# A change to a kernel

A Trainium2 kernel in raw Bass. Each change is traced through the code before it is run; then its result is given, and at the end why.

## The inputs

From the reference program:

~~~python
D_MODEL = 1024
BATCH = 1
SEQ = 256
DEPTH = 1
HEAD_DIM = 64
H_SB = 6
H_MOBA = 5
H_DSA = 5
W_SB = H_SB * HEAD_DIM
W_MOBA = H_MOBA * HEAD_DIM
W_DSA = H_DSA * HEAD_DIM
MOBA_BLOCK = 256
MOBA_TOPK = 3
MOBA_Q_CHUNK = 64
DSA_TOPK_MAX = 256
IDX_HEADS = 8
IDX_DIM = 64
Q_BLOCK = 128
D_FF = -(-8 * D_MODEL // (3 * 256)) * 256
N_BRANCH = 3
D_IN = 3 * W_SB + 3 * W_MOBA + 3 * W_DSA + IDX_HEADS * IDX_DIM + IDX_DIM + IDX_HEADS + N_BRANCH * D_MODEL
RMS_EPS = 1e-6
NEG_BIG = -1e30
ALIBI_HEADS = H_MOBA + H_DSA
kernel_name = "hybrid_sb_moba_dsa_adaln_sandwich"
_drawn_inputs = setup_inputs
def setup_inputs(seed: int = 0) -> dict:
    key = jax.random.key(seed)
    ks = jax.random.split(key, 16)
    nrm = lambda k, shape, s: jax.random.normal(k, shape, jnp.float32) * s
    L, D = DEPTH, D_MODEL
    return {
        "x": nrm(ks[0], (BATCH, SEQ, D), 1.0),
        "c": nrm(ks[1], (BATCH, D), 1.0),
        "w_ada": nrm(ks[2], (L, D, 6 * D), 0.5 * D ** -0.5),
        "b_ada": nrm(ks[3], (L, 6 * D), 0.01),
        "g_pre_mix": 1.0 + nrm(ks[4], (L, D), 0.02),
        "g_post_mix": 1.0 + nrm(ks[5], (L, D), 0.02),
        "w_in": nrm(ks[6], (L, D, D_IN), D ** -0.5),
        "b_gate": nrm(ks[7], (L, N_BRANCH * D), 0.01),
        "w_proj_sb": nrm(ks[8], (L, W_SB, D), W_SB ** -0.5),
        "w_proj_moba": nrm(ks[9], (L, W_MOBA, D), W_MOBA ** -0.5),
        "w_proj_dsa": nrm(ks[10], (L, W_DSA, D), W_DSA ** -0.5),
        "w_o": nrm(ks[11], (L, D, D), D ** -0.5),
        "g_pre_ffn": 1.0 + nrm(ks[12], (L, D), 0.02),
        "g_post_ffn": 1.0 + nrm(ks[13], (L, D), 0.02),
        "w_up": nrm(ks[14], (L, D, 2 * D_FF), D ** -0.5),
        "w_down": nrm(ks[15], (L, D_FF, D), D_FF ** -0.5),
    }
def setup_inputs(seed=0):
    import zlib
    import numpy as np
    out = dict(_drawn_inputs(seed))
    spreads = {}
    factors = {'b_ada': 2.875,
     'g_pre_mix': 2.873,
     'g_post_mix': 8.0,
     'b_gate': 21.505,
     'g_pre_ffn': 22.579,
     'g_post_ffn': 33.176}
    for name, (base, spread) in spreads.items():
        noise = np.random.default_rng([zlib.crc32(name.encode()), seed]).standard_normal(out[name].shape)
        drawn = base * np.exp(spread * noise) if base else spread * noise
        out[name] = __import__('jax').numpy.asarray(drawn.astype(out[name].dtype))
    for name, factor in factors.items():
        out[name] = (out[name] * factor).astype(out[name].dtype)
    return out
~~~

## The kernel

This version passes the check below. Parts that the changes do not touch are left out, as marked.

~~~python
from contextlib import ExitStack
import concourse.bass as bass
from concourse import mybir
F32 = mybir.dt.float32
F32R = mybir.dt.float32r
ALU = mybir.AluOpType
ACT = mybir.ActivationFunctionType
AX_X = mybir.AxisListType.X
P = 128
D = 1024
KC = D // P
S = 256
TT = S // P
HD = 64
# ... lines 15 to 19 left out
SCALE = HD ** -0.5
MASKED = -1e30
TAKEN = -3e38
LOWEST = -3.4e38
SLOPES = [2.0 ** (-8.0 * (i + 1) / (H_MB + H_DS)) for i in range(H_MB + H_DS)]
CAUSAL = 3 * P
BANK = 512
# ... lines 27 to 29 left out
T_QIX, T_KIX, T_QMB, T_KMB, T_QSB, T_KSB, T_QDS, T_KDS = 0, 4, 5, 8, 11, 14, 17, 20
V_MB, V_SB, V_DS = 0, W_MB, W_MB + W_SB
GATE_BLOCKS = 3 * D // BANK
MIX_BLOCKS = [(O_KIX, HD + H_IX), (O_QIX, W_IX), (O_QMB, W_MB - HD), (O_KMB - HD, HD + W_MB), (O_VMB, W_MB),
# ... lines 34 to 37 left out
PROJ_COLS = 256
N_PROJ = D // PROJ_COLS
B_PROJ = N_MIX
B_WO = B_PROJ + N_PROJ
B_FFN = B_WO + 2
FSTEP = 2 * P
N_FFN = FF // FSTEP
FIRST_BLOCK, FIRST_UNIT = 4, 10
# ... lines 46 to 49 left out
    def features(b, tile, cols, base=0):
# ... lines 51 to 73 left out
UNITS = mix_units()
# ... lines 75 to 143 left out
VEC_GATE, VEC_ADA, VEC_PRE_MIX, VEC_POST_MIX, VEC_PRE_FFN, VEC_POST_FFN, VEC_END = (
    0, 3 * KC, 9 * KC, 10 * KC, 11 * KC, 12 * KC, 13 * KC)
SIGMOID_FROM = max(EXP_AT) + 3
# ... lines 147 to 160 left out
def decoder_layer(nc, x, c, w_ada, b_ada, g_pre_mix, g_post_mix, w_in, b_gate, w_proj_sb,
                  w_proj_moba, w_proj_dsa, w_o, g_pre_ffn, g_post_ffn, w_up, w_down, out):
    ctx = ExitStack()
    with ctx:
        def sb(name, shape, dt=F32, scope=ctx):
            return scope.enter_context(nc.sbuf_tensor(name, shape, dt))
        def sem(name):
            return ctx.enter_context(nc.semaphore(name))
        raw = [sb(f"raw{i}", [P, KC * BANK]) for i in range(2)]
        whi = [sb(f"whi{i}", [P, KC * BANK], F32R) for i in range(2)]
        wlo = [sb(f"wlo{i}", [P, KC * BANK], F32R) for i in range(2)]
        xt = sb("xt", [P, TT, D])
        hcut = sb("hcut", [P, KC, 2, S], F32R)
        hhi, hlo = hcut[:, :, 0, :], hcut[:, :, 1, :]
        xn = sb("xn", [P, TT, D])
        hx = xn[:, :, :].rearrange("p t (k n) -> p t k n", n=P)
        ada_part = [xn[:, t, :] for t in range(TT)]
        diag = [xn[:, t, D - P:D] for t in range(TT)]
        gpart, gsum = [xn[:, t, :] for t in range(TT)]
        h32 = xn[:, :, :].rearrange("p t (k n) -> p (t k) n", n=S)
        ident = sb("ident", [P, P])
        ccol = sb("ccol", [P, KC])
# ... lines 183 to 188 stand in the diff
        var, root_, rinv = (sb(name, [P, 8]) for name in ("var", "root", "rinv"))
        warm = sb("warm", [P, 1])
        grow = [None, sb("grow1", [KC, P])]
        ones = sb("ones", [P, P], F32R)
        qscale = sb("qscale", [P, 6])
        mix = ExitStack()
        v = sb("v", [P, TT, D], scope=mix)
# ... lines 196 to 199 left out
        acc = sb("acc", [P, 2 * D], scope=mix)
        mrow = sb("mrow", [P, BANK], scope=mix)
# ... lines 202 to 207 left out
        vecs = sb("vecs", [P, VEC_END], scope=mix)
        score = sb("score", [P, CAUSAL], scope=mix)
        work = sb("work", [P, CAUSAL], scope=mix)
        wixt = work[0:HD + H_IX, 0:S]
        top8 = sb("top8", [P, TT, 8], scope=mix)
        bufa = [sb(f"bufa{i}", [P, CAUSAL], scope=mix) for i in range(2)]
# ... lines 214 to 219 stand in the diff
        gp = [[b[:, 0:S] for b in bufs] for bufs in ((bufa[0], bufa[1], bufp[0]), (bufp[1], buft[0], buft[1]))]
        mix.close()
        early = ExitStack()
        sb("early_pad", [P, (TT + 3 * KC // 4 + N_OCH // 4) * D + (N_OCH % 4 + FULL_OCH) * S], scope=early)
        wo_early = sb("wo_early", [P, 2, D], F32R, scope=early)
        early.close()
        start = ExitStack()
        ada = sb("ada", [P, KC, 2, BANK], scope=start)
# ... lines 228 to 230 left out
        gb = [None] + [sb(f"gb{g}", [P, D], scope=ffn) for g in (1, 2)]
        draw = [sb(f"draw{i}", [P, 2, D], scope=ffn) for i in range(2)]
        dhi = [sb(f"dhi{i}", [P, 2, D], F32R, scope=ffn) for i in range(2)]
        dlo = [sb(f"dlo{i}", [P, 2, D], F32R, scope=ffn) for i in range(2)]
# ... lines 235 to 237 left out
        flo = [sb(f"flo{i}", [P, 2, S], F32R, scope=ffn) for i in range(2)]
        ffn.close()
        psum = ctx.enter_context(nc.psum_tensor("psum", [P, 8, BANK], F32))
        bank = [psum[:, i, :] for i in range(8)]
        B_UNIT, B_Z, B_T, B_O, B_ADA = 0, 2, 4, 6, 7
# ... lines 243 to 249 stand in the diff
        x_raw_turned, root_ready, root_turned, rootrow_ready = (sem("x_raw_turned"), sem("root_ready"), sem("root_turned"),
                                                                sem("rootrow_ready"))
        row_kept, mod_turned, tmp_ready, chunk_hi, chunk_lo, chunk_done = (
            sem("row_kept"), sem("mod_turned"), sem("tmp_ready"), sem("chunk_hi"), sem("chunk_lo"), sem("chunk_done"))
        wo_in = [sem(f"wo_in{k}") for k in range(KC)]
# ... lines 255 to 260 left out
        w_hi, w_lo = sem("w_hi"), sem("w_lo")
        units = sem("units")
        unit_read = sem("unit_read")
        gemv = sem("gemv")
# ... lines 265 to 268 left out
        act_step, dve_step = sem("act_step"), sem("dve_step")
# ... lines 270 to 277 left out
        vec_in, vec_turned, vec_ready = sem("vec_in"), sem("vec_turned"), sem("vec_ready")
# ... lines 279 to 282 left out
        ln_ready, sp_ready, sp_masked, sums, a_ready, a_masked = (sem("ln_ready"), sem("sp_ready"), sem("sp_masked"),
                                                                 sem("sums"), sem("a_ready"), sem("a_masked"))
# ... lines 285 to 294 left out
        ada_dram = w_ada.rearrange("l (p k) n -> p (l k) n", k=KC)
# ... lines 296 to 309 left out
        def first_place(u):
            return bank[u // 2][:, S * (u % 2):S * (u % 2 + 1)]
        def mod_columns(half):
            return bank[6 + half][:, 0:KC].rearrange("p (c a) -> p a c", a=2)
        def block_view(buf, b):
# ... lines 315 to 319 left out
            if b < B_FFN:
                return buf[:, :].rearrange("p (k n) -> p k n", n=D)
            return buf[:, :].rearrange("p (k n) -> p k n", n=BANK)
        def block_parts(b):
            every = slice(None)
            if b == 1:
                return [(P, every, slice(P * q, P * (q + 1))) for q in range(4)]
            if b < N_MIX or b >= B_FFN:
                return [(P, slice(2 * q, 2 * q + 2), every) for q in range(4)]
            if b < B_WO:
                return [(P, slice(0, 3), every), (P, slice(3, 5), every), (P, slice(5, FULL_OCH), every),
                        (P, slice(FULL_OCH, N_OCH), every)]
            return [(P, slice(q, q + 1), every) for q in range(4)]
        gain_dram = nc.dram_tensor("gains", (3, D), F32).ap()
        GAIN_COLUMNS = [None, slice(0, KC), slice(KC, 2 * KC)]
# ... lines 335 to 337 left out
            return block_view(whi[(B_WO + half) % 2], B_WO)[:, kk, :]
        def hold(b):
            return BLOCK_DONE[b - 2] if b >= 2 else 0
        @block.sync
        def _(sp):
# ... lines 343 to 355 stand in the diff
                    sp.wait_ge(w_lo, 2 * (k - 2))
                view = chunk_view(raw, None, k)
                sp.dma_start(view[:, 0:Q_COLS], in_dram[:, k, O_QIX:O_QIX + Q_COLS]).then_inc(chunk_in[k], 16)
                heads = in_dram[:, k, O_QMB:O_QMB + 2 * W_MB].rearrange("p (a n) -> p a n", a=2)
                pairs, last = view[:, Q_COLS:CHUNK_COLS - P], view[:, CHUNK_COLS - P:CHUNK_COLS]
                sp.dma_start(pairs.rearrange("p (a n) -> p a n", a=2), heads[:, :, 0:W_MB - HD]).then_inc(chunk_in[k], 16)
                sp.dma_start(last.rearrange("p (a n) -> p a n", a=2), heads[:, :, W_MB - HD:W_MB]).then_inc(chunk_in[k], 16)
            def load(b):
                dst, arrived = raw[b % 2], raw_in[b % 2]
                if b < FIRST_BLOCK + 2:
                    sp.wait_ge(w_hi, (6, 2 * KC)[b - FIRST_BLOCK])
                    sp.wait_ge(w_lo, (6, 2 * KC)[b - FIRST_BLOCK])
                else:
                    sp.wait_ge(w_hi, 4 * (b - 1))
                    sp.wait_ge(w_lo, 4 * (b - 1))
                if b < N_MIX:
                    c0, n = MIX_BLOCKS[b]
                    if b in KEY_BLOCKS:
                        view = block_view(dst, b)
                        sp.dma_start(view[:, :, 0:n - HD], in_dram[:, :, c0 + HD:c0 + n]).then_inc(arrived, 16)
                        sp.dma_start(view[:, :, n - HD:n], in_dram[:, :, c0:c0 + HD]).then_inc(arrived, 16)
                    else:
                        sp.dma_start(block_view(dst, b), in_dram[:, :, c0:c0 + n]).then_inc(arrived, 16)
                elif b < B_WO:
                    c0 = PROJ_COLS * (b - B_PROJ)
                    view = block_view(dst, b)
                    cols = slice(c0, c0 + PROJ_COLS)
                    for w, k0, n, last in ((w_proj_sb, 0, 3, None), (w_proj_moba, 3, 2, 7), (w_proj_dsa, 5, 2, 8)):
                        sp.dma_start(view[:, k0:k0 + n, :],
                                     w[0, 0:n * P, cols].rearrange("(k p) n -> p k n", p=P)).then_inc(arrived, 16)
                        if last is not None:
                            for p0 in (0, HD):
                                sp.dma_start(view[p0:p0 + HD, last, :], w[0, n * P:n * P + HD, cols]).then_inc(arrived, 16)
                else:
# ... lines 390 to 398 stand in the diff
            def load_step(i, slot, first, third=False):
                view = block_view(raw[slot], B_FFN).rearrange("p k (a n) -> p k a n", a=2)
                if first:
                    sp.wait_ge(w_hi, 4 * (B_WO + 1 + i))
                    sp.wait_ge(w_lo, 4 * (B_WO + 1 + i))
                elif third:
                    sp.wait_ge(up_done, 4)
                else:
                    sp.wait_ge(up_hi, 4 * (i - 2))
                    sp.wait_ge(up_lo, 4 * (i - 2))
                for a in range(2):
                    sp.dma_start(view[:, :, a, :], up_dram[:, :, bass.ds(i * FSTEP + FF * a, FSTEP)]).then_inc(raw_in[slot], 16)
                if first:
                    sp.wait_ge(units, BLOCK_DONE[B_WO - 1])
                    sp.wait_ge(merged, KC)
                else:
                    sp.wait_ge(d_hi, i - 1)
                    sp.wait_ge(d_lo, i - 1)
                sp.dma_start(draw[slot][:, :, :], down_dram[:, bass.ds(2 * i, 2), :]).then_inc(down_in[slot], 16)
# ... lines 418 to 420 left out
            with sp.Fori(3, N_FFN - 1, 2) as i:
                load_step(i, 0, False)
                load_step(i + 1, 1, False)
            for t in range(TT):
                for n in range(2):
                    cols = slice(BANK * n, BANK * (n + 1))
                    sp.wait_ge(x_new, 4 + 2 * t + n + 1)
                    sp.dma_start(out_dram[:, t, cols], xt[:, t, cols]).then_inc(stored, 16)
            sp.wait_ge(stored, 16 * 2 * TT)
        @block.gpsimd
        def _(pool):
            pool.memset(ident[:, :], 0.0).then_inc(consts, 1)
            pool.wait_ge(consts, 1)
            pool.affine_select(out=ident[:, :], in_=ident[:, :], compare_op=ALU.not_equal, fill=1.0,
                               base=0, pattern=[[-1, P]], channel_multiplier=1).then_inc(ident_ready, 1)
            pool.memset(tri[:, :], -1.0).then_inc(consts, 1)
            pool.memset(neg1[:, :], -1.0).then_inc(consts, 1)
            pool.iota(bufa[0][:, 0:P].bitcast(mybir.dt.int32), pattern=[[1, P]], base=0, channel_multiplier=-1).then_inc(consts, 1)
            pool.iota(bufa[0][:, P:CAUSAL].bitcast(mybir.dt.int32), pattern=[[1, 2 * P]], base=-P, channel_multiplier=-1).then_inc(consts, 1)
            pool.wait_ge(consts, 5)
            pool.affine_select(out=tri[:, :], in_=tri[:, :], compare_op=ALU.is_ge, fill=0.0,
                               base=0, pattern=[[-1, P]], channel_multiplier=1).then_inc(consts, 1)
            pool.tensor_copy(dist[:, :], bufa[0][:, :].bitcast(mybir.dt.int32)).then_inc(consts, 1)
            pool.wait_ge(consts, 7)
            for c0 in (0, 2 * P):
                pool.affine_select(out=dist[:, c0:c0 + P], in_=dist[:, c0:c0 + P], compare_op=ALU.is_ge, fill=MASKED,
                                   base=0, pattern=[[-1, P]], channel_multiplier=1).then_inc(consts, 1)
            def load_part(n):
# ... lines 449 to 453 left out
                c0 = D * (2 * g + a)
# ... lines 455 to 463 left out
            for u in range(FIRST_UNIT, N_UNITS):
                if u == max(LOGIT_PAIR_AT):
                    pool.wait_ge(score_added, TT * H_IX)
                    for c0 in (0, 2 * P):
                        pool.affine_select(out=score[:, c0:c0 + P], in_=score[:, c0:c0 + P], compare_op=ALU.is_ge, fill=MASKED,
                                           base=0, pattern=[[-1, P]], channel_multiplier=1).then_inc(score_masked, 1)
                if u in SECOND_AT and SECOND_AT[u] in SB_NO:
# ... lines 471 to 473 left out
                    for c0 in (0, 2 * P):
                        pool.affine_select(out=buft[n % 2][:, c0:c0 + P], in_=buft[n % 2][:, c0:c0 + P], compare_op=ALU.is_gt, fill=0.0,
                                           base=0, pattern=[[1, P]], channel_multiplier=-1).then_inc(a_masked, 1)
# ... lines 477 to 514 left out
        def _(act):
            steps = [0]
            def then(ins):
                steps[0] += 1
                ins.then_inc(act_step, 1)
                act.wait_ge(act_step, steps[0])
            def cut_hi(b, q):
# ... lines 522 to 527 left out
                p, chunks, cols = block_parts(b)[q]
# ... lines 529 to 544 left out
            def modulate(t):
                act.wait_ge(x_turned, 2 * t + 1)
                act.wait_ge(col_ready, 3)
                for c in range(4):
                    ins = act.activation(hx[:, t, c, :], bank[B_TURNED[t]][:, P * c:P * (c + 1)], ACT.Identity,
                                         bias=col[1][:, 8 + c:9 + c], scale=col[2][:, c:c + 1])
                ins.then_inc(h_act, 1)
            def cut_h(t):
                tokens = slice(P * t, P * (t + 1))
                for half, ready in enumerate((h_act, h_dve)):
                    act.wait_ge(ready, t + 1)
                    act.activation(hhi[:, 4 * half:4 * half + 4, tokens], hx[:, t, 4 * half:4 * half + 4, :],
                                   ACT.Copy).then_inc(h_hi, 1)
            def keep_gain(g):
                act.wait_ge(gain_turned, g)
                act.activation(grow[g][:, :], bank[B_ADA][0:KC, 0:P], ACT.Copy).then_inc(grow_ready, 1)
            def take_unit(u):
                b, what, c0, n, dest = UNITS[u]
                src = first_place(u) if u < FIRST_UNIT else bank[B_UNIT + u % 2]
                act.wait_ge(units, 2 * (u // 2) + 2 if u < FIRST_UNIT else u + 1)
                if what == "index keys and weights":
                    act.activation(qk[0:HD, dest, :], src[0:HD, 0:S], ACT.Copy)
                    act.activation(qk[HD:2 * HD, dest, :], src[0:HD, 0:S], ACT.Copy)
                    ins = act.activation(wixt[HD:n, :], src[HD:n, 0:S], ACT.Copy)
                elif what == "features":
                    scale = SCALE if T_QSB <= dest < T_KSB else 1.0
                    if T_QMB <= dest < T_KMB:
                        scale = qscale[0:n, dest - T_QMB:dest - T_QMB + 1]
                    elif T_QDS <= dest < T_KDS:
                        scale = qscale[0:n, 3 + dest - T_QDS:4 + dest - T_QDS]
                    ins = act.activation(qk[0:n, dest, :], src[0:n, 0:S], ACT.Copy, scale=scale)
                elif what == "last head":
                    for part in range(2):
                        scale = {T_QMB + 2: SCALE / SLOPES[8], T_QDS + 2: SCALE / SLOPES[9]}.get(dest[part], 1.0)
                        ins = act.activation(qk[0:HD, dest[part], :], src[HD * part:HD * (part + 1), 0:S], ACT.Copy, scale=scale)
                elif what == "values":
                    ins = act.activation(v[:, dest[0], dest[1]:dest[1] + n], src[:, 0:n], ACT.Copy)
                else:
                    if u == FIRST_GATE:
                        act.wait_ge(vec_ready, 1)
                    ins = act.activation(gates[:, dest, :], src[:, 0:S], ACT.Sigmoid if u >= SIGMOID_FROM else ACT.Identity,
                                         bias=vecs[:, VEC_GATE + dest:VEC_GATE + dest + 1])
                ins.then_inc(unit_read, 1)
            for w, k0 in ((b_ada, VEC_ADA), (g_pre_mix, VEC_PRE_MIX), (b_gate, VEC_GATE),
# ... lines 589 to 593 left out
            act.activation(csil[:, :], ccol[:, :], ACT.Silu).then_inc(c_ready, 1)
            act.wait_ge(c_ready, 1)
            load_roots()
            act.wait_ge(x_in[0], 16)
            act.activation(squares0[0], xt[:, 0, :], ACT.Square, accum_out=ssq[:, 0, 0:1]).then_inc(ss_ready, 2)
            for i in (0, 2):
                act.wait_ge(x_raw_turned, i + 1)
# ... lines 601 to 617 stand in the diff
                    act.wait_ge(consts, 3)
                    act.activation(ones[:, :], neg1[:, :], ACT.Copy, scale=-1.0).then_inc(ones_set, 1)
                if k == 1:
                    act.preload_act_table_set("natural_log_exp_and_others")
            for q in range(4):
                cut_hi(FIRST_BLOCK, q)
            for u in range(FIRST_UNIT):
                take_unit(u)
            for u in range(FIRST_UNIT, N_UNITS):
                for b, q in PIECES_AT.get(u, []):
                    cut_hi(b, q)
                if u in EXP_AT and EXP_AT[u] in SB_NO:
# ... lines 630 to 637 left out
                    then(act.activation(e, z, ACT.Abs))
                    then(act.activation(e, e, ACT.Exp, scale=-1.0))
# ... lines 640 to 647 left out
                if u in EXP_AT and EXP_AT[u] in SOFT_NO:
# ... lines 649 to 651 left out
                    if n >= 2:
                        if n - 2 in SB_NO:
                            act.wait_ge(sums, SB_NO[n - 2] + 1)
                        else:
                            act.wait_ge(p_turned, SOFT_NO[n - 2] + 1)
                    for t, (c0, c1) in enumerate(((0, P), (P, CAUSAL))):
                        ins = act.activation(bufp[n % 2][:, c0:c1], bufa[n % 2][:, c0:c1], ACT.Exp,
                                             scale=SLOPES[2 * h + (branch == "ds")],
                                             bias=smax[:, n % 2, t:t + 1], accum_out=ssum[:, n % 2, t:t + 1])
                    ins.then_inc(exp_ready, 1)
                if u in OUTPUT_AT:
# ... lines 663 to 665 left out
                    act.activation(ohi[0:parts, ch, :], bank[B_O][0:parts, 0:S], ACT.Copy).then_inc(o_hi, len(heads))
# ... lines 667 to 775 left out
        def _(dve):
            steps = [0]
            def then(ins):
                steps[0] += 1
                ins.then_inc(dve_step, 1)
                dve.wait_ge(dve_step, steps[0])
            def cut_lo(b, q):
                dve.wait_ge(w_hi, 4 * b + q + 1)
                p, chunks, cols = block_parts(b)[q]
# ... lines 785 to 807 left out
            def spread_root(j, t):
                dve.tensor_scalar(diag[t], ident[:, :], rinv[:, j:j + 1], None, ALU.mult).then_inc(xn_ready, 1)
            def modulate(t):
                dve.wait_ge(x_turned, 2 * t + 2)
                for c in range(4, 8):
                    ins = dve.tensor_scalar(hx[:, t, c, :], bank[B_TURNED[t] + 1][:, P * (c - 4):P * (c - 3)], col[2][:, c:c + 1],
                                            col[1][:, 8 + c:9 + c], ALU.mult, ALU.add)
                ins.then_inc(h_dve, 1)
            def cut_h(t):
                tokens = slice(P * t, P * (t + 1))
                for half in range(2):
                    dve.wait_ge(h_hi, 2 * t + half + 1)
                    dve.tensor_tensor(hlo[:, 4 * half:4 * half + 4, tokens], hx[:, t, 4 * half:4 * half + 4, :],
                                      hhi[:, 4 * half:4 * half + 4, tokens].bitcast(F32), ALU.subtract).then_inc(h_lo, 1)
            def columns(g):
# ... lines 823 to 826 left out
                then(dve.tensor_tensor(m.rearrange("p (j c) -> p j c", j=4), vecs[:, bias:bias + 2 * KC].rearrange("p (j c) -> p j c", j=4),
                                       turned_sums, ALU.subtract))
                if g == 1:
                    ins = dve.tensor_tensor(first, first, vecs[:, VEC_POST_MIX:VEC_POST_MIX + KC], ALU.mult)
                else:
                    ins = dve.scalar_tensor_tensor(first, first, 1.0, vecs[:, VEC_PRE_FFN:VEC_PRE_FFN + KC], ALU.add, ALU.mult)
                then(ins)
                dve.sem_inc(col_ready, 1)
            def accumulate(n):
                g, k, a = ADA_PARTS[n]
                sums, part = acc[:, D * a:D * (a + 1)], ada_part[n % 2]
# ... lines 838 to 840 left out
                elif n:
                    dve.wait_ge(acc_done, n)
                if k == 0:
                    ins = dve.tensor_scalar(sums, part, csil[:, 0:1], None, ALU.mult)
                else:
                    ins = dve.scalar_tensor_tensor(sums, part, csil[:, k:k + 1], sums, ALU.mult, ALU.add)
                ins.then_inc(acc_done, 1)
            def rows(g):
                dve.wait_ge(summed, g)
                dve.tensor_copy(mrow[:, :], bank[B_ADA][:, :]).then_inc(m_ready, 1)
            for i, (h, ds) in enumerate((h, ds) for ds in (0, 1) for h in (0, 2, 4)):
# ... lines 852 to 857 stand in the diff
            dve.tensor_reduce(pick[:, :], ident[:, :].rearrange("p (b a r) -> p a b r", a=2, r=32)[:, :, :, 0], AX_X, ALU.add).then_inc(pick_ready, 1)
            dve.wait_ge(x_in[1], 16)
            dve.tensor_tensor_reduce(squares0[1], xt[:, 1, :], xt[:, 1, :], 1.0, 0.0, ALU.mult, ALU.add,
                                     ssq[:, 0, 1:2]).then_inc(ss_ready, 2)
            for i in (1, 3):
                dve.wait_ge(x_raw_turned, i + 1)
                dve.tensor_copy(h32[:, 2 * i:2 * i + 2, :], turned_two(i)).then_inc(x_kept_dve, 1)
            dve.wait_ge(vec_turned, 1)
            then(dve.tensor_copy(vecs[:, :], bank[4][:, 0:VEC_END]))
            dve.wait_ge(ss_ready, 4)
            then(dve.tensor_scalar(var[:, 0:TT], ssq[:, 0, :], 1.0 / D, EPS, ALU.mult, ALU.add))
            dve.sem_inc(var_ready, 2)
            then(dve.tensor_scalar(vecs[:, VEC_ADA + KC:VEC_ADA + 2 * KC], vecs[:, VEC_ADA + KC:VEC_ADA + 2 * KC], 1.0, None, ALU.add))
            dve.sem_inc(vec_ready, 1)
            dve.wait_ge(sqrt_ready, 2)
            v2, r2, t2 = var[:, 0:TT], rinv[:, 0:TT], root_[:, 0:TT]
            then(dve.reciprocal(r2, t2))
            then(dve.tensor_tensor(t2, v2, r2, ALU.mult))
            then(dve.tensor_tensor(t2, t2, r2, ALU.mult))
            then(dve.tensor_scalar(t2, t2, -0.5, 1.5, ALU.mult, ALU.add))
            dve.tensor_tensor(r2, r2, t2, ALU.mult).then_inc(root_ready, 1)
            dve.wait_ge(root_turned, 1)
            dve.tensor_copy(rootrow, bank[3][:, S:2 * S]).then_inc(rootrow_ready, 1)
            def chunk_cut_lo(k):
# ... lines 882 to 894 stand in the diff
                if k % 4 < 2:
                    dve.wait_ge(x_kept_act, k // 4 + 1)
                else:
                    dve.wait_ge(x_kept_dve, k // 4 + 1)
                if k >= 2:
                    dve.wait_ge(chunk_hi, k - 1)
                dve.scalar_tensor_tensor(htmp[k % 2], h32[:, k, :], col[0][:, KC + k:KC + k + 1], rootrow,
                                         ALU.mult, ALU.mult).then_inc(tmp_ready, 1)
            def chunk_rest(k):
                dve.wait_ge(chunk_hi, k + 1)
                dve.scalar_tensor_tensor(hlo[:, k, :], htmp[k % 2], col[0][:, k:k + 1], hhi[:, k, :].bitcast(F32),
                                         ALU.add, ALU.subtract).then_inc(chunk_lo, 1)
# ... lines 907 to 918 stand in the diff
            def reach(n):
                return dsel if HEADS[n][0] == "ds" else dist
            for u in range(FIRST_UNIT, N_UNITS):
                for b, q in PIECES_AT.get(u, []):
                    cut_lo(b, q)
                if u == FIRST_UNIT:
                    dve.wait_ge(wix_turned, 1)
                    then(dve.tensor_copy(wix[:, :, :], bank[B_ADA][:, 0:TT * H_IX].rearrange("p (t h) -> p t h", t=TT)))
                    dve.sem_inc(wix_ready, 1)
                if u in LOGIT_PAIR_AT:
                    for h in (2 * LOGIT_PAIR_AT[u], 2 * LOGIT_PAIR_AT[u] + 1):
# ... lines 930 to 932 left out
                        for t, (c0, c1) in enumerate(((0, P), (P, CAUSAL))):
                            w = wix[:, t, h:h + 1]
                            if h == 0:
                                ins = dve.tensor_scalar(score[:, c0:c1], bufp[0][:, c0:c1], w, 0.0, ALU.mult, ALU.add)
                            else:
                                ins = dve.scalar_tensor_tensor(score[:, c0:c1], bufp[h % 2][:, c0:c1], w, score[:, c0:c1],
                                                               ALU.mult, ALU.add)
                            ins.then_inc(score_added, 1)
# ... lines 941 to 947 left out
                if u in NORM_AT and NORM_AT[u] in SOFT_NO:
# ... lines 949 to 952 left out
                    for t, (c0, c1) in enumerate(((0, P), (P, CAUSAL))):
                        ins = dve.tensor_scalar(bufp[n % 2][:, c0:c1], bufp[n % 2][:, c0:c1], ssum[:, n % 2, t:t + 1], None, ALU.mult)
                    ins.then_inc(p_ready, 1)
                if u in EXP_AT and EXP_AT[u] in SB_NO:
# ... lines 957 to 960 left out
                    if n >= 2:
                        if n - 2 in SB_NO:
                            dve.wait_ge(sums, SB_NO[n - 2] + 1)
                        else:
                            dve.wait_ge(p_turned, SOFT_NO[n - 2] + 1)
                    dve.scalar_tensor_tensor(bufp[n % 2][:, :], z, 0.0, bufa[n % 2][:, :], ALU.max, ALU.add).then_inc(sp_ready, 1)
                if u in SCORES_AT and SCORES_AT[u] in SOFT_NO:
# ... lines 968 to 975 left out
                    for t, (c0, c1) in enumerate(((0, P), (P, CAUSAL))):
                        ins = dve.tensor_tensor_reduce(bufa[n % 2][:, c0:c1], z[:, c0:c1], reach(n)[:, c0:c1], 1.0, LOWEST,
# ... lines 978 to 980 left out
                if u in ROUND_AT:
# ... lines 982 to 986 left out
                    for t, c0, c1 in halves:
                        ins = dve.max(top8[:, t, :], src[:, c0:c1])
                    then(ins)
                    for t, c0, c1 in halves:
                        ins = dve.match_replace(work[:, c0:c1], top8[:, t, :], src[:, c0:c1], TAKEN)
# ... lines 992 to 1060 left out
            def f_tile(i, slot, j, whole=False):
# ... lines 1062 to 1069 left out
                dve.tensor_tensor(fsil[slot][:, j, :], usum[:, j, :], fsil[slot][:, j, :], ALU.mult).then_inc(f_ready, 1)
# ... lines 1071 to 1073 left out
            def gate_part_sum(i):
# ... lines 1075 to 1077 left out
                dve.scalar_tensor_tensor(gsum, gpart, csil_all[:, bass.ds(i - 1, 1)], gsum, ALU.mult, ALU.add).then_inc(gate_done, 1)
# ... lines 1079 to 1105 left out
            dve.tensor_tensor(wlo[0][:, 0:D], gsum, whi[0][:, 0:D].bitcast(F32), ALU.subtract).then_inc(gate_lo, 1)
# ... lines 1107 to 1109 left out
            for n in range(2):
                cols = slice(BANK * n, BANK * (n + 1))
                then(dve.tensor_tensor(gb[2][:, cols], gb[2][:, cols], bank[B_UP[0][n]][:, :], ALU.mult))
            for t in range(TT):
                add_residual(1, t)
        @block.tensor
        def _(pe):
            def three(dst, a, b, first, last):
# ... lines 1118 to 1148 stand in the diff
                        pe.wait_ge(x_in[t], 16)
# ... lines 1150 to 1163 stand in the diff
                    pe.wait_ge(wix_ready, 1)
                else:
                    pe.wait_ge(grow_ready, 1)
                for j in range(PART_COLS[g] // BANK):
                    mm = pe.matmul(bank[B_ADA][32 * j:32 * j + 32, :], neg1[:, 0:32], acc[:, BANK * j:BANK * (j + 1)],
                                   start=True, stop=True, tile_position=(0, 32 * j))
                mm.then_inc(summed, 1)
            def turn_rows(g):
                pe.wait_ge(m_ready, g)
                for n in range(4):
                    mm = pe.transpose(bank[B_ADA][:, P * n:P * (n + 1)], mrow[:, P * n:P * (n + 1)], ident[:, :])
                mm.then_inc(m_turned, 1)
            def turn_gain(g):
                pe.wait_ge(col_ready, g + 1)
                pe.transpose(bank[B_ADA][0:KC, 0:P], col[g][:, GAIN_COLUMNS[g]], ident[:, :]).then_inc(gain_turned, 1)
            def turn_x(t):
                pe.wait_ge(xn_ready, t + 1)
                for half in range(2):
                    for c in range(4 * half, 4 * half + 4):
                        dst = bank[B_TURNED[t] + half][:, P * (c % 4):P * (c % 4 + 1)]
                        mm = pe.matmul(dst, xt[:, t, P * c:P * (c + 1)], diag[t], start=True, stop=True)
                    mm.then_inc(x_turned, 1)
            def unit(u):
                b, what, c0, n, dest = UNITS[u]
                if u < FIRST_UNIT + 2:
                    pe.wait_ge(unit_read, 2 * (u - FIRST_UNIT + 1))
# ... lines 1190 to 1192 left out
                for k in range(KC):
                    if k % 2 == 0 and UNITS[u - 1][0] != b:
                        pe.wait_ge(w_hi, 4 * b + k // 2 + 1)
                        pe.wait_ge(w_lo, 4 * b + k // 2 + 1)
# ... lines 1197 to 1204 left out
            def query_major(heads, done):
                for dst, q, k, p0 in heads:
                    pe.matmul(dst[:, 0:P], q[p0:p0 + HD, 0:P], k[p0:p0 + HD, 0:P], start=True, stop=True)
                for dst, q, k, p0 in heads:
                    pe.matmul(dst[:, P:CAUSAL], q[p0:p0 + HD, P:S], k[p0:p0 + HD, :], start=True, stop=True).then_inc(done, 1)
            def key_major(heads, done):
                for dst, q, k, p0 in heads:
                    pe.matmul(dst[:, 0:S], k[p0:p0 + HD, 0:P], q[p0:p0 + HD, :], start=True, stop=False, skip_group_check=True)
                for dst, q, k, p0 in heads:
                    pe.matmul(dst[:, S:CAUSAL], k[p0:p0 + HD, P:S], q[p0:p0 + HD, P:S], start=False, stop=True,
                              skip_group_check=True).then_inc(done, 1)
# ... lines 1216 to 1231 left out
            def second(n):
                if n in SB_NO:
# ... lines 1234 to 1237 left out
                    pe.matmul(z[:, P:S], neg1[:, :], s[:, S:CAUSAL], start=False, stop=True, skip_group_check=True).then_inc(sums, 1)
                else:
# ... lines 1240 to 1246 left out
                    for c in range(3):
                        mm = pe.transpose(bank[B_T][:, P * c:P * (c + 1)], bufp[n % 2][:, P * c:P * (c + 1)], ident[:, :])
                    mm.then_inc(p_turned, 1)
            def output(heads):
# ... lines 1251 to 1257 left out
                for keys in range(2):
                    for n in heads:
                        h, v0 = HEADS[n][1], HEADS[n][4]
                        p0, a = HD * (h % 2), buft[n % 2]
                        dst, cols = bank[B_O][p0:p0 + HD, :], slice(v0 + HD * h, v0 + HD * (h + 1))
                        if keys == 0:
                            pe.matmul(dst[:, 0:S], v[:, 0, cols], a[:, 0:S], start=True, stop=False, skip_group_check=True)
                        else:
                            pe.matmul(dst[:, P:S], v[:, 1, cols], a[:, S:CAUSAL], start=False, stop=True,
                                      skip_group_check=True).then_inc(o_ready, 1)
            pe.wait_ge(ident_ready, 1)
            for i in range(4):
                turn_raw_x(i)
# ... lines 1271 to 1309 stand in the diff
                    pe.wait_ge(col_ready, 1)
                    for t in range(TT):
                        mm = pe.transpose(bank[B_ADA][:, H_IX * t:H_IX * (t + 1)], wixt[HD:HD + H_IX, P * t:P * (t + 1)],
                                          ident[HD:HD + H_IX, HD:HD + H_IX])
                    mm.then_inc(wix_turned, 1)
# ... lines 1315 to 1336 left out
            for f in range(KC):
                b = B_PROJ + f // 2
                if f % 2 == 0:
                    pe.wait_ge(w_hi, 4 * (b + 1))
                    pe.wait_ge(w_lo, 4 * (b + 1))
# ... lines 1342 to 1351 left out
                for i, branch in enumerate(("sb", "mb", "ds")):
                    dst = bank[2 * i + 1 - f % 2][:, 0:S]
# ... lines 1354 to 1360 left out
            def out_part(t, half, n, kk):
                b, k, cols = B_WO + half, 4 * half + kk, slice(BANK * n, BANK * (n + 1))
# ... lines 1363 to 1493 left out
~~~

## The check

Each version is built for the chip and then run in the instruction-level simulator with its race detector on. The run must end, and the outputs must be finite and agree with the reference within bounds. A version can fail by a data race, a semaphore race, a deadlock, NaN or inf, wrong values, a read of memory that it has not written, or a refusal by the build. The simulator fills memory that was never written with NaN and refuses most reads of bytes that still belong to an earlier tile. The race detector takes semaphore waits and drains, with what follows from them, as order. Queue order serves between TensorE's matmuls and transposes, except in the row-tile case below; on another engine it does not order a compute instruction's write after an earlier compute instruction's read, whatever the distance. It also counts as data races, when nothing orders them, two engines on one PSUM bank and 32-partition quadrant, reads included; two matmuls from different row tiles of one tiling mode into one bank and quadrant; and two Pool instructions in which different Q7 cores both read or both write the same 16 partitions, the cores being counted from each operand's start partition. A wait on an engine's compute instruction covers its earlier compute instructions. Most reads of SBUF or PSUM bytes last written under another tensor's name are refused, padding included.

## Change 1, to the kernel above

~~~diff
--- before.py
+++ after.py
@@ -183,6 +183,7 @@
         csil_all = sb("csil", [P, KC + 1])
         csil = csil_all[:, 0:KC]
         pick = sb("pick", [P, 2])
+        one = sb("one", [P, 1])
         crep = sb("crep", [P, KC, 32])
         col = [sb(f"col{g}", [P, 16]) for g in range(3)]
         ssq = sb("ssq", [P, 8, 2])
@@ -214,6 +215,7 @@
         bufp = [sb(f"bufp{i}", [P, CAUSAL], scope=mix) for i in range(2)]
         buft = [sb(f"buft{i}", [P, CAUSAL], scope=mix) for i in range(2)]
         squares0 = [acc[:, D * t:D * (t + 1)] for t in range(TT)]
+        late_sums = acc[:, D:2 * D]
         htmp, rootrow = [b[:, 0:S] for b in bufp], buft[0][:, 0:S]
         smax = sb("smax", [P, 2, TT], scope=mix)
         ssum = sb("ssum", [P, 2, TT], scope=mix)
@@ -243,7 +245,8 @@
         B_Y = ((6, 0), (4, 6))
         B_TURNED = (2, 4)
         B_UP = ((2, 3), (0, 1))
-        ada_in = [sem(f"ada_in{p}") for p in range(KC)]
+        ada_in = [sem(f"ada_in{p}") for p in range(KC // 2)]
+        late_in, late_summed, one_set, mod_first = [sem(f"late_in{k}") for k in range(KC)], sem("late_summed"), sem("one_set"), sem("mod_first")
         chunk_in = [sem(f"chunk_in{k}") for k in range(KC)]
         ident_ready, pick_ready = sem("ident_ready"), sem("pick_ready")
         x_kept_act, x_kept_dve = sem("x_kept_act"), sem("x_kept_dve")
@@ -343,13 +346,13 @@
             sp.dma_start(ccol[:, :], c.rearrange("b (p k) -> p (b k)", k=KC)).then_inc(c_in, 16)
             for t in range(TT):
                 sp.dma_start(xt[:, t, :], x_dram[:, t, :]).then_inc(x_in[t], 16)
-            def load_ada(half):
+            def load_ada():
                 for p in range(KC // 2):
-                    if half:
-                        sp.wait_ge(gemv, p + 1)
                     for a in range(2):
-                        cols = slice(D * a + BANK * half, D * a + BANK * (half + 1))
-                        sp.dma_start(ada[:, 2 * p:2 * p + 2, a, :], ada_dram[:, 2 * p:2 * p + 2, cols]).then_inc(ada_in[4 * half + p], 16)
+                        sp.dma_start(ada[:, 2 * p:2 * p + 2, a, :], ada_dram[:, 2 * p:2 * p + 2, D * a:D * a + BANK]).then_inc(ada_in[p], 16)
+            def load_late(k):
+                sp.wait_ge(gemv, k // 2 + 1)
+                sp.dma_start(ada[:, k, :, :], ada_dram[:, k, 0:2 * D].rearrange("p (a n) -> p a n", a=2)[:, :, BANK:D]).then_inc(late_in[k], 16)
             def load_chunk(k):
                 if k >= 6:
                     sp.wait_ge(w_hi, 2 * (k - 2))
@@ -390,9 +393,11 @@
                     k0 = 4 * (b - B_WO)
                     for kk in range(4):
                         sp.dma_start(block_view(dst, b)[:, kk, :], wo_dram[:, k0 + kk, :]).then_inc(wo_in[k0 + kk], 16)
+            load_ada()
             for k in range(KC):
-                if k % 4 == 0:
-                    load_ada(k // 4)
+                if k == KC // 2:
+                    for i in range(KC):
+                        load_late(i)
                 load_chunk(k)
             for b in range(FIRST_BLOCK, B_FFN):
                 load(b)
@@ -601,17 +606,11 @@
                 act.activation(h32[:, 2 * i:2 * i + 2, :], turned_two(i), ACT.Copy).then_inc(x_kept_act, 1)
             act.wait_ge(var_ready, 2)
             act.activation(root_[:, 0:TT], var[:, 0:TT], ACT.Sqrt).then_inc(sqrt_ready, 2)
-            def keep_row(half):
-                act.wait_ge(gemv, 4 * half + 4)
-                if half:
-                    act.wait_ge(mod_turned, half)
-                act.activation(mrow[:, :], bank[5][:, :], ACT.Copy).then_inc(row_kept, 1)
-            keep_row(0)
+            act.wait_ge(gemv, KC // 2)
+            act.activation(mrow[:, :], bank[5][:, :], ACT.Copy).then_inc(row_kept, 1)
             for k in range(KC):
                 act.wait_ge(chunk_in[k], 48)
                 act.activation(chunk_view(whi, end_hi, k), chunk_view(raw, None, k), ACT.Copy).then_inc(w_hi, 2)
-                if k == 4:
-                    keep_row(1)
                 act.wait_ge(tmp_ready, k + 1)
                 act.activation(hhi[:, k, :], htmp[k % 2], ACT.Identity, bias=col[0][:, k:k + 1]).then_inc(chunk_hi, 1)
                 if k == 2:
@@ -852,6 +851,7 @@
                 for odd in range(2 if h < 4 else 1):
                     ins = dve.memset(qscale[HD * odd:HD * (odd + 1), i:i + 1], SCALE / SLOPES[2 * (h + odd) + ds])
             ins.then_inc(qscale_set, 1)
+            dve.memset(one[:, :], 1.0).then_inc(one_set, 1)
             dve.wait_ge(c_ready, 1)
             dve.tensor_copy(crep[:, :, :], csil[:, :, None].to_broadcast([P, KC, 32])).then_inc(c_ready, 1)
             dve.wait_ge(ident_ready, 1)
@@ -882,13 +882,21 @@
                 dve.wait_ge(w_hi, 2 * (k + 1))
                 dve.tensor_tensor(chunk_view(wlo, end_lo, k), chunk_view(raw, None, k),
                                   chunk_view(whi, end_hi, k).bitcast(F32), ALU.subtract).then_inc(w_lo, 2)
-            def half_columns(half):
-                dve.wait_ge(mod_turned, half + 1)
-                c0, sums = 4 * half, mod_columns(half)
-                scale, base = col[0][:, KC + c0:KC + c0 + 4], VEC_ADA + KC + c0
-                then(dve.tensor_tensor(scale, sums[:, 1, :], vecs[:, base:base + 4], ALU.add))
-                then(dve.tensor_tensor(scale, scale, vecs[:, VEC_PRE_MIX + c0:VEC_PRE_MIX + c0 + 4], ALU.mult))
-                then(dve.tensor_tensor(col[0][:, c0:c0 + 4], sums[:, 0, :], vecs[:, VEC_ADA + c0:VEC_ADA + c0 + 4], ALU.add))
+            def chunk_columns(c0, c1):
+                n, sums = c1 - c0, mod_columns(int(c0 in (0, 4)))[:, :, c0 % 4:c0 % 4 + c1 - c0]
+                scale, base = col[0][:, KC + c0:KC + c1], VEC_ADA + KC + c0
+                then(dve.tensor_tensor(scale, sums[:, 1, :], vecs[:, base:base + n], ALU.add))
+                then(dve.tensor_tensor(scale, scale, vecs[:, VEC_PRE_MIX + c0:VEC_PRE_MIX + c1], ALU.mult))
+                then(dve.tensor_tensor(col[0][:, c0:c1], sums[:, 0, :], vecs[:, VEC_ADA + c0:VEC_ADA + c1], ALU.add))
+            def late_sum(k):
+                dve.wait_ge(late_in[k], 16)
+                part = ada[:, k, :, :].rearrange("p a n -> p (a n)")
+                if k == 0:
+                    ins = dve.tensor_scalar(late_sums, part, csil[:, 0:1], None, ALU.mult)
+                else:
+                    dve.wait_ge(late_summed, k)
+                    ins = dve.scalar_tensor_tensor(late_sums, part, csil[:, k:k + 1], late_sums, ALU.mult, ALU.add)
+                ins.then_inc(late_summed, 1)
             def chunk_scaled(k):
                 if k == 0:
                     dve.wait_ge(rootrow_ready, 1)
@@ -907,12 +915,21 @@
             for k in range(KC):
                 if k:
                     chunk_cut_lo(k)
-                if k % 4 == 0:
-                    half_columns(k // 4)
+                if k == 0:
+                    dve.wait_ge(mod_first, 1)
+                    chunk_columns(0, 1)
+                elif k == KC // 2:
+                    dve.wait_ge(mod_turned, 2)
+                    chunk_columns(4, 8)
                 chunk_scaled(k)
                 if k == 0:
                     chunk_cut_lo(k)
                 chunk_rest(k)
+                if k == 0:
+                    dve.wait_ge(mod_turned, 1)
+                    chunk_columns(1, 4)
+                for i in {2: (0, 1), 3: range(2, KC)}.get(k, ()):
+                    late_sum(i)
             dve.sem_inc(col_ready, 1)
             for q in range(4):
                 cut_lo(FIRST_BLOCK, q)
@@ -1118,31 +1135,37 @@
                 pe.matmul(dst, a[0], b[0], start=first, stop=False)
                 pe.matmul(dst, a[0], b[1], start=False, stop=False)
                 return pe.matmul(dst, a[1], b[0], start=False, stop=last)
-            def row_products(half, p):
-                pe.wait_ge(ada_in[4 * half + p], 32)
-                if half == 0 and p == 0:
+            def row_products(p):
+                pe.wait_ge(ada_in[p], 32)
+                if p == 0:
                     pe.wait_ge(c_ready, 2)
-                elif p == 0:
-                    pe.wait_ge(row_kept, half)
                 for odd in range(2):
                     for a in range(2):
                         p0 = 64 * odd + 32 * a
                         mm = pe.matmul(bank[5][p0:p0 + 32, :], crep[:, 2 * p + odd, :], ada[:, 2 * p + odd, a, :],
                                        start=p == 0, stop=p == KC // 2 - 1, tile_position=(0, p0))
                 mm.then_inc(gemv, 1)
-            def turn_row(half):
-                pe.wait_ge(row_kept, half + 1)
-                if half == 0:
-                    pe.wait_ge(pick_ready, 1)
-                    pe.wait_ge(x_kept_act, 1)
-                    pe.wait_ge(x_kept_dve, 1)
+            def turn_row():
+                pe.wait_ge(row_kept, 1)
+                pe.wait_ge(pick_ready, 1)
+                pe.wait_ge(x_kept_act, 1)
+                pe.wait_ge(x_kept_dve, 1)
                 for c in range(4):
-                    mm = pe.matmul(bank[6 + half][:, 2 * c:2 * c + 2], mrow[:, P * c:P * (c + 1)], pick[:, :], start=True, stop=True)
+                    mm = pe.matmul(bank[6 if c else 7][:, 2 * c:2 * c + 2], mrow[:, P * c:P * (c + 1)], pick[:, :], start=True, stop=True)
+                    if c == 0:
+                        mm.then_inc(mod_first, 1)
                 mm.then_inc(mod_turned, 1)
-            PRODUCTS_AT = {(1, 4): 0, (1, 9): 1, (2, 4): 2, (2, 9): 3}
-            def warm_up(n):
+            def turn_late_sums():
+                pe.wait_ge(late_summed, KC)
+                pe.wait_ge(one_set, 1)
+                for c in range(4):
+                    for a in range(2):
+                        cols = slice(BANK * a + P * c, BANK * a + P * (c + 1))
+                        mm = pe.matmul(bank[7][:, 2 * c + a:2 * c + a + 1], late_sums[:, cols], one[:, :], start=True, stop=True)
+                mm.then_inc(mod_turned, 1)
+            def warm_up(n, place=2):
                 for _ in range(n):
-                    pe.transpose(bank[2][:, 0:P], ident[:, :], ident[:, :])
+                    pe.transpose(bank[place][:, 0:P], ident[:, :], ident[:, :])
             def turn_raw_x(i):
                 for t in range(TT):
                     if i == 0:
@@ -1150,14 +1173,16 @@
                     for c in (2 * i, 2 * i + 1):
                         mm = pe.transpose(turned(c)[:, P * t:P * (t + 1)], xt[:, t, P * c:P * (c + 1)], ident[:, :])
                 mm.then_inc(x_raw_turned, 1)
-            def first_unit(u, k):
+            def first_unit(u, k, passes=(0, 1, 2)):
                 b, what, c0, n, dest = UNITS[u]
                 base = CHUNK_COLS - P if what == "last head" else CHUNK_BASE[b] + c0
                 wh, wl = [chunk_view(x, ends, k)[:, base:base + n] for x, ends in ((whi, end_hi), (wlo, end_lo))]
-                dst = first_place(u)[0:n, :]
-                pe.matmul(dst, wh, hhi[:, k, :], start=k == 0 and u in (1, 2, 4, 6, 8), stop=False, skip_group_check=True)
-                pe.matmul(dst, wh, hlo[:, k, :], start=False, stop=False, skip_group_check=True)
-                return pe.matmul(dst, wl, hhi[:, k, :], start=False, stop=k == KC - 1, skip_group_check=True)
+                products = ((wh, hhi), (wh, hlo), (wl, hhi))
+                for i in passes:
+                    w, h = products[i]
+                    mm = pe.matmul(first_place(u)[0:n, :], w, h[:, k, :], start=k == 0 and i == 0 and u in (1, 2, 4, 6, 8),
+                                   stop=k == KC - 1 and i == 2, skip_group_check=True)
+                return mm
             def sum_acc(g):
                 pe.wait_ge(acc_done, PARTS_UNTIL[g])
                 if g == 1:
@@ -1271,39 +1296,50 @@
             pe.wait_ge(vec_in, 16 * 6)
             pe.transpose(bank[4][:, 0:VEC_END], vec_rows[:, :], ident[0:VEC_END, 0:VEC_END]).then_inc(vec_turned, 1)
             for p in range(KC // 2):
-                row_products(0, p)
+                row_products(p)
                 if p < KC // 2 - 1:
                     warm_up(8)
             pe.wait_ge(root_ready, 1)
             for t in range(TT):
                 mm = pe.transpose(bank[3][:, S + P * t:S + P * (t + 1)], rinv[:, t:t + 1].to_broadcast([P, P]), ident[:, :])
             mm.then_inc(root_turned, 1)
-            turn_row(0)
-            warm_up(16)
-            for k in range(KC):
+            turn_row()
+            warm_up(4)
+            first_order = [1, 0] + list(range(2, FIRST_UNIT))
+            pe.wait_ge(w_hi, 2)
+            pe.wait_ge(chunk_hi, 1)
+            for u in first_order:
+                if u == 1:
+                    pe.wait_ge(x_kept_act, 2)
+                elif u == 2:
+                    pe.wait_ge(x_kept_dve, 2)
+                elif u == 6:
+                    pe.wait_ge(rootrow_ready, 1)
+                elif u == 8:
+                    pe.wait_ge(vec_ready, 1)
+                first_unit(u, 0, (0,))
+            pe.wait_ge(w_lo, 2)
+            for u in first_order:
+                first_unit(u, 0, (2,))
+            pe.wait_ge(chunk_lo, 1)
+            for u in first_order:
+                mm = first_unit(u, 0, (1,))
+            mm.then_inc(chunk_done, 1)
+            for k in range(1, KC):
                 pe.wait_ge(w_hi, 2 * (k + 1))
                 pe.wait_ge(w_lo, 2 * (k + 1))
                 pe.wait_ge(chunk_hi, k + 1)
                 pe.wait_ge(chunk_lo, k + 1)
-                for n in range(FIRST_UNIT):
-                    u = n ^ 1 if k == 0 and n < 2 else n
-                    if k == 0 and n == 0:
-                        pe.wait_ge(x_kept_act, 2)
-                    if k == 0 and u == 2:
-                        pe.wait_ge(x_kept_dve, 2)
-                    if k == 0 and u == 6:
-                        pe.wait_ge(rootrow_ready, 1)
-                    if k == 0 and u == 8:
-                        pe.wait_ge(vec_ready, 1)
+                for u in range(FIRST_UNIT):
                     mm = first_unit(u, k)
                     if k == KC - 1:
                         mm.then_inc(units, 1)
-                    elif n == FIRST_UNIT - 1:
+                    elif u == FIRST_UNIT - 1:
                         mm.then_inc(chunk_done, 1)
-                    if (k, n) in PRODUCTS_AT:
-                        row_products(1, PRODUCTS_AT[k, n])
-                    if (k, n) == (3, 1):
-                        turn_row(1)
+                if k == KC // 2 - 1:
+                    warm_up(6, 5)
+                    turn_late_sums()
+                    warm_up(8, 5)
             for u in range(FIRST_UNIT, N_UNITS):
                 unit(u)
                 if u == FIRST_UNIT:
~~~

### Trace

1. The diff, hunk by hunk.
- SBUF: `one` [P,1] is added in the outer scope.
- `late_sums = acc[:, D:2 * D]`, the same bytes as `squares0[1]`.
- Semaphores: `ada_in` drops from 8 to 4; `late_in` (8), `late_summed`, `one_set` and `mod_first` are added.
- SP: `load_ada()` loads only the first 512 columns of each 1024; `load_late(k)` fills `ada[:, k]` with the second 512. The eight late loads stand between chunks 3 and 4.
- ACT: one `mrow` copy of bank 5 instead of two; the copy at k=4 goes.
- DVE: memset of `one`; `chunk_columns(c0, c1)` for `half_columns`; `late_sum(k)`; the calls in the chunk loop.
- PE: `row_products(p)`, `turn_row()` split over banks 7 and 6, `turn_late_sums()` into bank 7, `warm_up` with a bank, `first_unit` with passes.
- PE main sequence: chunk 0 is done pass by pass over banks 0-4, and the late sums follow chunk 3.

2. `one` is written by `dve.memset(one[:, :], 1.0).then_inc(one_set, 1)` and first read after `pe.wait_ge(one_set, 1)`. Growth is a few bytes. Net new semaphores are seven; the total cannot be formed because many declarations are left out.

3. Do the late loads overwrite `ada` while PE reads it? `load_late(k)` waits `gemv >= k // 2 + 1`. `row_products(p)` reads chunks 2p and 2p+1 and increments on its last matmul. For k=0,1 the wait is 1 (p=0); for k=7 it is 4 (p=3). The Trainium skill's TensorE page states that matmuls start and complete in program order, so the last one covers the rest. Closed.

4. Shapes of the late load: the source is `ada_dram[:, k, 0:2 * D]` viewed as [P,2,1024] and cut to `BANK:D`, giving [P,2,512]; the destination `ada[:, k, :, :]` is [P,2,512]. One DMA raises `late_in[k]` by 16, and `dve.wait_ge(late_in[k], 16)` asks for that. Each load has its own semaphore, so partial completions cannot mix. First loads: two DMAs per p, hence `ada_in[p]` 32, as PE waits.

5. Does `late_sums` clash with `squares0[1]` or with `accumulate`? The DVE square into `acc[:, D:2D]` raises `ss_ready` by 2, ACT by 2; DVE waits `ss_ready >= 4` before the chunk loop. So `late_sum(0)` writes after it, with order. For k≥1 `dve.wait_ge(late_summed, k)` orders the read of the previous sum. `late_sum(0)` reads nothing of `acc`. PE reads after `late_summed >= 8`. Later DVE writes in `accumulate` follow DVE's `mod_turned >= 2`, raised by the last late matmul. Name is `acc` throughout. Closed.

6. Does `ada` alias `acc`, or other live `mix` bytes, for longer than before? `ada` is 8·2·512·4 = 32768 bytes at the start of the `mix` region. `v` takes 8192; the lines after it are left out. Any reuse through `take_unit` waits for `units`, raised only at k=7, after PE passed `late_summed >= 8` at k=3; so every DVE read of `ada` is earlier. As to `acc` itself: the passing code squares into `acc` while nothing visible orders that against the `ada` loads, which speaks for disjoint bytes, but the offset lines are left out. The `end_hi` buffers, also left out, are written by ACT at chunks 6 and 7, behind `tmp_ready`; DVE gives those after `mod_turned >= 2`, so late sums are dead by then wherever they lie.

7. Arithmetic of the late sums. `csil[:, k]` times row (p k) of `w_ada`, summed over k on DVE, then `matmul(bank[7][:, 2c+a], late_sums[:, cols], one)` sums over p. `cols` starts at 512a+128c, that is, column 1024a + 512 + 128c of the weight: chunk 4+c of part a. `mod_columns(1)` reads column 2c+a as [a, c]. Right. Operands are fp32 in SBUF, output [128,1] fp32 in PSUM. Each matmul has `start=True`; the PSUM page says that clears bits and not data, and nothing accumulates there, so neighbours keep their values.

8. `turn_row`: c=0 to bank 7 columns 0:2, c=1..3 to bank 6 columns 2..7. `chunk_columns(0,1)`: `c0 in (0, 4)` gives bank 7, slice 0:1. `chunk_columns(1,4)`: bank 6, slice 1:4. `chunk_columns(4,8)`: bank 7, slice 0:4. All agree, and `scale` widths 1, 3, 4 match n.

9. Is there a bank conflict on 6 or 7? DVE reads bank 7 after `mod_first`; PE then writes bank 6, then bank 2, then 0-4. The next PE write to bank 7 comes at k=3, behind `chunk_hi >= 1`, which follows `tmp_ready` and so the DVE read. DVE reads bank 6 after `mod_turned >= 1`; nothing printed writes it until `output`. DVE reads bank 7 again after `mod_turned >= 2`, while PE writes bank 5. The next PE write in bank 7 is `wix_turned`, behind `col_ready >= 1`. The raw x transposes' banks are in left-out lines; `turn_row` waits `x_kept_act` 1 and `x_kept_dve` 1 before writing either bank. Old code wrote 6 behind the same two waits, which is consistent.

10. `warm_up(6, 5)` and `warm_up(8, 5)` overwrite bank 5. ACT's copy of it raises `row_kept`, awaited in `turn_row`. Closed. `warm_up(4)` into bank 2 precedes u=4 on the same queue.

11. Chunk 0 in passes. Pass 0 (wh·hhi) waits `w_hi` 2 and `chunk_hi` 1; pass 2 (wl·hhi) `w_lo` 2; pass 1 (wh·hlo) `chunk_lo` 1. Each operand is covered. `start` falls only on i=0 for u = 1, 2, 4, 6, 8; order 1,0,2,3,... means the clear in each bank precedes its partner's first write, and passes 2 and 1 have no start. A start in another bank clears nothing here. Bank 0 waits `x_kept_act` 2, bank 1 `x_kept_dve` 2, bank 3 `rootrow_ready`, bank 4 `vec_ready`: all on the first pass, in the same places as before. `chunk_done` gets 1 at k=0 and 1 for each of k=1..6, total 7, as before; `units` gets 10 at k=7.

12. Columns of `col[0]`. At k=0 DVE makes column 0, scales chunk 0, and after `chunk_rest(0)` makes columns 1-3 before `chunk_scaled(1)`. ACT's bias `col[0][:, k:k+1]` waits `tmp_ready >= k+1`, raised after the three `then` waits. ACT reading column 0 overlaps no write. Columns 4-7 likewise precede `chunk_scaled(4)`.

13. Can it hang? SP issues chunks 0-3, then waits `gemv` up to 4, which needs only `ada_in`, `c_ready` and x. Then chunks 4, 5; chunk 6 waits `w_hi` and `w_lo` 8, given by chunks 0-3. DVE at k=3 finishes `chunk_rest(3)` first, raising `chunk_lo` to 4, then does `late_sum(2..7)`. PE at k=3 needs `chunk_lo` 4, then `late_summed` 8, then gives `mod_turned` 2. DVE at k=4 first waits `w_hi` 10: ACT cuts chunk 4 before it waits `tmp_ready` 5, and `chunk_in[4]` was issued already. No cycle. At k=0 DVE waits `mod_first`, which needs `row_kept` and earlier x work only.

14. Do removed counts leave a waiter short? `gemv` ends at 4, `row_kept` at 1, `mod_turned` at 2. The printed waiters ask for at most 4, 1 and 2. Left-out lines might ask for more, which cannot be judged.

15. The riskiest new access is the DVE sum in `acc[:, D:2D]`, read by PE; `pe.wait_ge(late_summed, KC)` before and `dve.wait_ge(mod_turned, 2)` after close it. No printed line leaves an order, bank, count or shape open, so the forecast is a pass, with the left-out waits and offsets as the remaining risk.

Verdict before the run: it passes the check (chance of passing: 85 in 100).

### Result

The version passed the check. It also gave the right result on a Trainium2 chip.

## Why change 1 passed

A near version failed with a data race:

~~~text
PsumBankConflict: PSUM bank conflict (core 0): DVE READ(psum) and the earlier PE WRITE(psum) both use PSUM bank 6, partitions 0-31, and nothing orders them: the earlier instruction is PE instruction #63 and engine DVE is only synchronized with PE instructions through #60.
Prior Instruction I-2216 :  PE Matmult out=[dt.float32@psum_set+3078:[[4096, 128], [1, 2]]] in=[dt.float32@pick_set:[[2, 128], [1, 2]], dt.float32@mrow_set+384:[[512, 128], [1, 128]]] start_tensor_calc=True stop_tensor_calc=True tile_size=(128, 128) tile_position=(0, 0)  update:S[mod_turned]++1
[cut]
~~~

From that version to this one:

~~~diff
--- before.py
+++ after.py
@@ -884,5 +884,5 @@
                                   chunk_view(whi, end_hi, k).bitcast(F32), ALU.subtract).then_inc(w_lo, 2)
             def chunk_columns(c0, c1):
-                n, sums = c1 - c0, mod_columns(c0 // 4)[:, :, c0 % 4:c0 % 4 + c1 - c0]
+                n, sums = c1 - c0, mod_columns(int(c0 in (0, 4)))[:, :, c0 % 4:c0 % 4 + c1 - c0]
                 scale, base = col[0][:, KC + c0:KC + c1], VEC_ADA + KC + c0
                 then(dve.tensor_tensor(scale, sums[:, 1, :], vecs[:, base:base + n], ALU.add))
@@ -1150,6 +1150,7 @@
                 pe.wait_ge(pick_ready, 1)
                 pe.wait_ge(x_kept_act, 1)
+                pe.wait_ge(x_kept_dve, 1)
                 for c in range(4):
-                    mm = pe.matmul(bank[6][:, 2 * c:2 * c + 2], mrow[:, P * c:P * (c + 1)], pick[:, :], start=True, stop=True)
+                    mm = pe.matmul(bank[6 if c else 7][:, 2 * c:2 * c + 2], mrow[:, P * c:P * (c + 1)], pick[:, :], start=True, stop=True)
                     if c == 0:
                         mm.then_inc(mod_first, 1)
@@ -1158,5 +1159,4 @@
                 pe.wait_ge(late_summed, KC)
                 pe.wait_ge(one_set, 1)
-                pe.wait_ge(x_kept_dve, 1)
                 for c in range(4):
                     for a in range(2):
~~~

Chunk 0 needs its columns before the rest of the row is turned, so the change splits `mod_turned` with an earlier signal, `mod_first`, raised after the c = 0 matmul. DVE then reads that result while PE is still writing c = 1 to 3. This is safe only if the two are in different banks. `bank[6 if c else 7]` puts c = 0 alone in bank 7, and `mod_columns(int(c0 in (0, 4)))` makes `chunk_columns(0, 1)` read bank 7 and `chunk_columns(1, 4)` bank 6, the latter after `mod_turned >= 1`.

The near version wrote all four into `bank[6]` and read `mod_columns(c0 // 4)`, bank 6 for c0 = 0. Its message names the result: DVE reads bank 6 synchronized only through PE #60, while PE #63 writes there. Offset 3078 is bank 6, column 6, and `mrow_set+384` is c = 3, so #60 is the c = 0 matmul. Disjoint columns do not help: the PSUM page and the checker both count bank and quadrant.

The wait `x_kept_dve` moved from `turn_late_sums` into `turn_row`, since bank 7 is now written there. Leaving it behind was not run.

The trace in hindsight. The forecast was right. Steps 8 and 9 decided it: they matched each `chunk_columns` call to its bank and noted that DVE reads bank 7 after `mod_first` while PE writes bank 6. Step 13 is too narrow in two places. It says that `gemv` needs only `ada_in`, `c_ready` and x, but PE also waits `ident_ready` and `pe.wait_ge(vec_in, 16 * 6)` before the first `row_products`. It says that `mod_first` needs `row_kept` and earlier x work only, but `turn_row` also waits `pick_ready`. The pass shows that no cycle runs through these waits. Step 15 named the DVE sum in `acc` as the riskiest access; the near run shows that the early `mod_first` read was a real risk too, and step 9 had closed it. Step 6 rested on left-out offsets of `ada` and `acc`, step 9 on the left-out banks of the raw x transposes, and step 14 on left-out waiters. The pass settles those doubts for the simulator, and the right result on the chip agrees.

To carry over. When a signal is moved up to release a reader after the first of several matmuls, check that the remaining matmuls write another PSUM bank than the one being read. Check also that the reader's bank index and the waits guarding the newly used bank moved with it.
